# A change to a kernel

A Trainium2 kernel in raw Bass. Each change is traced through the code before it is run; then its result is given, and at the end why.

## The inputs

From the reference program:

~~~python
D_MODEL = 2048
BATCH = 1
SEQ = 512
DEPTH = 1
HEAD_DIM = 64
ATTN_GROUPS = ((128, 1), (512, 4), (2048, 16))
N_ATTN_GROUPS = len(ATTN_GROUPS)
ATTN_HEADS_PER_GROUP = 8
ATTN_HEADS = N_ATTN_GROUPS * ATTN_HEADS_PER_GROUP
ATTN_WIDTH = ATTN_HEADS * HEAD_DIM
ATTN_OUT_WIDTH = ATTN_HEADS_PER_GROUP * HEAD_DIM
ALIBI_MAX_BIAS = 8.0
RWKV_HEADS = 16
RWKV_WIDTH = RWKV_HEADS * HEAD_DIM
DECAY_LORA = 64
ICLR_LORA = 64
GATE_LORA = 160
N_DIRS = 2
N_BRANCHES = 2
RWKV_IN_WIDTH = 3 * RWKV_WIDTH + DECAY_LORA + ICLR_LORA + GATE_LORA
IN_WIDTH = 3 * ATTN_WIDTH + RWKV_IN_WIDTH + N_BRANCHES * D_MODEL
FFN_HIDDEN = -(-8 * D_MODEL // (3 * 256)) * 256
RMS_EPS = 1e-6
GN_EPS = 64e-5
L2_EPS = 1e-12
NEG_INF = -1e30
kernel_name = 'hybrid_dilated_attn_rwkv7_swiglu'
_drawn_inputs = setup_inputs
def setup_inputs(seed: int = 0) -> dict:
    key = jax.random.key(seed)
    ks = jax.random.split(key, 26)
    f32 = jnp.float32
    def nrm(k, shape, scale):
        return jax.random.normal(k, shape, f32) * scale
    L, C = DEPTH, RWKV_WIDTH
    ramp = jnp.linspace(-6.0, -1.0, C, dtype=f32)
    return {
        'x': nrm(ks[0], (BATCH, SEQ, D_MODEL), 1.0),
        'norm1_w': 1.0 + nrm(ks[1], (L, D_MODEL), 0.05),
        'w_in': nrm(ks[2], (L, D_MODEL, IN_WIDTH), D_MODEL ** -0.5),
        'b_gate': nrm(ks[3], (L, N_BRANCHES, D_MODEL), 0.1),
        'q_norm_w': 1.0 + nrm(ks[4], (L, HEAD_DIM), 0.05),
        'k_norm_w': 1.0 + nrm(ks[5], (L, HEAD_DIM), 0.05),
        'shift_mu_prev': jax.random.uniform(ks[6], (L, RWKV_IN_WIDTH), f32, 0.0, 0.5),
        'shift_mu_next': jax.random.uniform(ks[7], (L, RWKV_IN_WIDTH), f32, 0.0, 0.5),
        'decay_w0': ramp + nrm(ks[8], (L, N_DIRS, C), 0.1),
        'decay_w2': nrm(ks[9], (L, N_DIRS, DECAY_LORA, C), 0.5 * DECAY_LORA ** -0.5),
        'iclr_a0': nrm(ks[10], (L, N_DIRS, C), 0.1),
        'iclr_a2': nrm(ks[11], (L, N_DIRS, ICLR_LORA, C), 0.5 * ICLR_LORA ** -0.5),
        'gate_g2': nrm(ks[12], (L, GATE_LORA, C), GATE_LORA ** -0.5),
        'k_k': 0.85 + nrm(ks[13], (L, C), 0.05),
        'k_a': 1.0 + nrm(ks[14], (L, C), 0.05),
        'r_k': nrm(ks[15], (L, RWKV_HEADS, HEAD_DIM), 0.1),
        'ln_x_w': 1.0 + nrm(ks[16], (L, C), 0.05),
        'ln_x_b': nrm(ks[17], (L, C), 0.02),
        'w_branch_attn': nrm(ks[18], (L, ATTN_OUT_WIDTH, D_MODEL), ATTN_OUT_WIDTH ** -0.5),
        'w_branch_rwkv': nrm(ks[19], (L, C, D_MODEL), C ** -0.5),
        'w_out': nrm(ks[20], (L, D_MODEL, D_MODEL), D_MODEL ** -0.5),
        'norm2_w': 1.0 + nrm(ks[21], (L, D_MODEL), 0.05),
        'w_ffn_gate': nrm(ks[22], (L, D_MODEL, FFN_HIDDEN), D_MODEL ** -0.5),
        'w_ffn_up': nrm(ks[23], (L, D_MODEL, FFN_HIDDEN), D_MODEL ** -0.5),
        'w_ffn_down': nrm(ks[24], (L, FFN_HIDDEN, D_MODEL), FFN_HIDDEN ** -0.5),
    }
def setup_inputs(seed=0):
    import zlib
    import numpy as np
    out = dict(_drawn_inputs(seed))
    spreads = {}
    factors = {'b_gate': 4.112,
     'q_norm_w': 8.0,
     'k_norm_w': 8.0,
     'decay_w2': 4.689,
     'iclr_a0': 4.052,
     'k_k': 4.098,
     'k_a': 2.991,
     'ln_x_w': 3.573,
     'ln_x_b': 8.0}
    for name, (base, spread) in spreads.items():
        noise = np.random.default_rng([zlib.crc32(name.encode()), seed]).standard_normal(out[name].shape)
        drawn = base * np.exp(spread * noise) if base else spread * noise
        out[name] = __import__('jax').numpy.asarray(drawn.astype(out[name].dtype))
    for name, factor in factors.items():
        out[name] = (out[name] * factor).astype(out[name].dtype)
    return out
~~~

## The kernel

This version passes the check below. Parts that the changes do not touch are left out, as marked.

~~~python
from contextlib import ExitStack
import numpy as np
import concourse.bass as bass
from concourse import mybir
F32 = mybir.dt.float32
F32R = mybir.dt.float32r
ALU = mybir.AluOpType
ACT = mybir.ActivationFunctionType
AX = mybir.AxisListType
P = 128
SEQ, D_MODEL = 512, 2048
TT = SEQ // P
KD = D_MODEL // P
HEAD_DIM = 64
ATTN_GROUPS = ((128, 1), (512, 4), (2048, 16))
ATTN_HPG = 8
ATTN_HEADS = 24
ATTN_WIDTH = ATTN_HEADS * HEAD_DIM
RW = 1024
NPAIR = RW // P
# ... lines 21 to 25 left out
COL_RKV = 3 * ATTN_WIDTH
# ... lines 27 to 30 left out
ROW_ATTN, ROW_RKV = 0, 3 * ATTN_WIDTH
# ... lines 32 to 40 left out
NQ = 4
# ... lines 42 to 60 left out
def weight_stream(nc, ctx, g, tag=""):
# ... lines 62 to 69 left out
    g.out_stored = [nc.alloc_semaphore(f"out_stored{s}{tag}") for s in range(2)]
# ... lines 71 to 82 left out
    at = 0
# ... lines 84 to 98 left out
def products(pe, g, n, ks, bank, hi, lo, start=True, stop=True):
# ... lines 100 to 107 left out
    at = PARAMS[name][0] + i
# ... lines 109 to 128 left out
def attention_consts(pool, g, consts):
    pool.memset(g.sel[:, :, :], 0.0).then_inc(consts, 1)
    pool.wait_ge(consts, 1)
    pool.affine_select(out=g.sel[:, :, :], in_=g.sel[:, :, :], compare_op=ALU.not_equal, fill=1.0, base=0,
                       pattern=[[-1, ATTN_HPG], [0, HEAD_DIM]], channel_multiplier=1).then_inc(consts, 1)
    for j, (off, dil) in enumerate(((0, 1), (-64, 1), (-P, 1), (0, 4))):
        n = 2 * P if j < 3 else P
        pool.iota(g.dist[:, j, 0:n], base=off * dil, pattern=[[dil, n]], channel_multiplier=-dil,
                  allow_small_or_imprecise_dtypes=True).then_inc(consts, 1)
    pool.iota(g.dist[:, 4, 0:P], base=0, pattern=[[16, P]], channel_multiplier=-16,
              allow_small_or_imprecise_dtypes=True).then_inc(consts, 1)
    for gr in range(3):
        for h in range(ATTN_HPG):
            v = -2.0 ** (-8.0 * (gr * ATTN_HPG + h + 1) / ATTN_HEADS)
            pool.memset(g.slope[:, gr, h:h + 1], v).then_inc(consts, 1)
def attention_windows(pool, g, consts, dist_abs):
    pool.wait_ge(dist_abs, 2)
    pool.wait_ge(consts, 31)
    FAR = 1e33
    for j, off in enumerate((0, -64, -P, 0)):
        n = 2 * P if j < 3 else P
        v = g.dist[:, j, 0:n]
        for k, sg in enumerate((1, -1)):
            pool.affine_select(out=v, in_=v, compare_op=ALU.is_ge, fill=FAR, base=64 + sg * off,
                               pattern=[[sg, n]], channel_multiplier=-sg).then_inc(consts, 1)
            pool.wait_ge(consts, 31 + 2 * j + k + 1)
    v = g.dist[:, 4, 0:P].rearrange("p (n b) -> p n b", b=32)
    pool.affine_select(out=v, in_=v, compare_op=ALU.is_ge, fill=FAR, base=0,
                       pattern=[[-32, 4], [0, 32]], channel_multiplier=1).then_inc(consts, 1)
    pool.wait_ge(consts, 40)
    pool.affine_select(out=v, in_=v, compare_op=ALU.is_ge, fill=FAR, base=31,
                       pattern=[[32, 4], [0, 32]], channel_multiplier=-1).then_inc(consts, 1)
NUNIT = 2 * 2 * NCH
AHEAD = 4
# ... lines 163 to 169 stand in the diff
PRE_RAW, PRE_HI, PRE_LO = 4, 3, 2
HS = SEQ // 2
PE_SLOT = (("x1", "u"), ("ab", "v"), ("lx", "u"), ("ak", "v"), ("x3", "u"), ("av", "v"), ("qg", "u"),
           ("bk", "v"), ("yh", "u"), ("akv", "v"), ("ts", "u"))
GATE_SHARE = {"ab": 2, "ak": 2, "av": 3, "bk": 3, "akv": 3, "ts": 3}
DVE_SLOT = (("ab", "v"), ("xadd", "u"), ("ak", "v"), ("decays", "w"), ("qg", "u"), ("operands", "w"), ("state", "u"))
ACT_SLOT = (("x1", "u"), ("wx", "u"), ("ux", "u"), ("at", "v"), ("vt", "v"), ("bt", "v"), ("kt", "v"),
            ("exps", "w"), ("v", "w"), ("st", "u"), ("akv", "v"), ("y", "u"), ("bd", "w"))
SLOTS = range(-AHEAD - 1, NUNIT)
def tiles_before(slot):
    first, last, total = AHEAD + 1, NUNIT - AHEAD, KD * NGATE
    k = slot + first
    if k <= first:
        return KD * max(k, 0)
    ends = 13 * AHEAD
    if slot <= last:
        return KD * first + (total - KD * first - ends) * slot // last
    return min(total - ends + 13 * (slot - last), total)
def tiles_after(slot, name):
    names = list(GATE_SHARE)
    share = sum(GATE_SHARE[x] for x in names[:names.index(name) + 1])
    return tiles_before(slot) + (tiles_before(slot + 1) - tiles_before(slot)) * share // KD
def next_halves(slot):
    return [h for h in range(2 * NGATE) if tiles_before(slot + 1) <= KH * h < tiles_before(slot + 2)]
def slab_end(slot):
    c, done = divmod(tiles_before(slot), KD)
    return c, KD - done
SOON = 6
# ... lines 198 to 202 left out
def bonus_in(slot):
    b, odd = divmod(slot + AHEAD - 1, 2)
    return b if not odd and 0 <= b < 2 * NPAIR else None
def unit_at(slot, which):
    return slot + {"u": 0, "v": AHEAD, "w": AHEAD + 1}[which]
# ... lines 208 to 211 left out
def slot_counts(stages):
    counts, c = {}, 0
    for slot in SLOTS:
        for name, which in stages:
            n = unit_at(slot, which)
# ... lines 217 to 221 left out
def phase_scan(nc, g, a, zt, yt, nb, yb):
    w_in = a["w_in"].rearrange("l (k p) n -> (l p) k n", p=P)
    with ExitStack() as ctx:
# ... lines 225 to 227 left out
        bank = [ctx.enter_context(nc.psum_tensor(f"sbank{b}", [P, NQ, P], F32)) for b in range(6)]
# ... lines 229 to 253 left out
        made, taken_dve, taken_act = sem("scan_made"), sem("scan_taken_dve"), sem("scan_taken_act")
# ... lines 255 to 265 left out
        def place(n):
            it, s = divmod(n, 2)
            h, i = divmod(it, NCH)
# ... lines 269 to 286 left out
        with nc.Block() as block:
# ... lines 288 to 314 left out
            def _(sp):
                def load(n):
                    s, h, at = place(n)
                    rows = lambda base: zt[base + h * (NQ * P):base + (h + 1) * (NQ * P), at:at + CH].rearrange("(q p) c -> p q c", p=P)
                    for dst, base in ((sw_in, ROW_SW + s * RW), (kk_in, ROW_KK), (ic_in, ROW_IC + s * RW), (k_in, ROW_RKV + RW),
                                      (r_in, ROW_RKV), (v_in, ROW_RKV + 2 * RW)):
                        sp.dma_start(dst[:, :, :], rows(base)).then_inc(landed, 16)
                def weights(h):
# ... lines 323 to 325 left out
                    sp.dma_start(raw_half(w_raw, h), w_in[:, k:k + KH, COL_GATES + (c + EARLY_GATES) * P:COL_GATES + (c + EARLY_GATES + 1) * P]
                                 ).then_inc(w_landed[place_of(h, RING)], 16)
                def store_gate(c):
                    if c is not None:
                        row = ROW_MIX + (c + EARLY_GATES) * P
# ... lines 331 to 335 left out
                for slot in SLOTS:
# ... lines 337 to 339 left out
                    if 0 <= v < NUNIT:
                        it, s = divmod(v, 2)
# ... lines 342 to 362 left out
                    if slot % 2 and 0 <= slot + 1 < NUNIT:
# ... lines 364 to 367 left out
                        for s in S2:
                            n = 2 * it + s
                            if n >= 2:
                                sp.wait_ge(made, PE_AT["x3", n - 2])
# ... lines 372 to 393 left out
                    if u == NUNIT - AHEAD:
                        sp.wait_ge(made, PE_AT["bk", NUNIT - 1])
# ... lines 396 to 406 left out
            def _(act):
# ... lines 408 to 429 left out
                for slot in SLOTS:
# ... lines 431 to 434 left out
                    for name, which in ACT_SLOT:
                        n = unit_at(slot, which)
# ... lines 437 to 444 left out
                        if name == "x1":
                            act.wait_ge(made, PE_AT["x1", n])
                            act.copy(x1[:, :, :], bank[0][:, :, :]).then_inc(taken_act, 1)
                        elif name == "at":
                            act.wait_ge(made, PE_AT["av", n])
# ... lines 450 to 457 left out
                        elif name == "bt":
                            act.wait_ge(made, PE_AT["bk", n])
# ... lines 460 to 462 left out
                        elif name == "wx":
                            act.wait_ge(made, PE_AT["x3", n])
# ... lines 465 to 473 left out
                        elif name == "v":
                            act.wait_ge(landed, 96 * (n + 1))
                            if n >= 1:
                                act.wait_ge(made, PE_AT["av", n - 1])
                            act.copy(av[:, :, CH:P], ordered(v_in, s)).then_inc(taken_act, 1)
                        elif name == "bd":
                            act.wait_ge(taken_dve, DVE_AT["operands", n])
                            if n >= 1:
                                act.wait_ge(made, PE_AT["ak", n - 1])
# ... lines 483 to 489 left out
                        elif name == "akv":
                            act.wait_ge(made, PE_AT["akv", n])
                            compact(xar[st][:, :, 0:CH], bank[3], taken_act)
                        elif name == "y":
                            act.wait_ge(made, PE_AT["yh", n])
# ... lines 495 to 497 left out
                        elif name == "st":
                            act.wait_ge(made, PE_AT["yh", n])
# ... lines 500 to 506 left out
            def _(dve):
# ... lines 508 to 536 left out
                for slot in SLOTS:
# ... lines 538 to 541 left out
                    for name, which in DVE_SLOT:
                        n = unit_at(slot, which)
# ... lines 544 to 555 left out
                        if name == "ab":
                            dve.wait_ge(made, PE_AT["ab", n])
# ... lines 558 to 561 left out
                        elif name == "xadd":
                            dve.wait_ge(made, PE_AT["lx", n])
                            dve.tensor_tensor(xar[st][:, :, 0:P], xar[st][:, :, 0:P], bank[2][:, :, :], ALU.add).then_inc(taken_dve, 1)
                        elif name == "ak":
                            dve.wait_ge(made, PE_AT["ak", n])
# ... lines 567 to 585 left out
                        elif name == "qg":
                            dve.wait_ge(made, PE_AT["qg", n])
                            dve.tensor_tensor(qg[:, :, 0:CH], xar[st][:, :, P:3 * CH], bank[2][:, :, 0:CH], ALU.add)
                            dve.tensor_tensor(qg[:, :, CH:P], eyes, bank[2][:, :, CH:P], ALU.add).then_inc(taken_dve, 1)
                        elif name == "operands":
                            dve.wait_ge(taken_act, ACT_AT["exps", n])
                            dve.wait_ge(prep_chain, 4 * n + 4)
                            if n >= 1:
                                dve.wait_ge(made, PE_AT["bk", n - 1])
# ... lines 595 to 604 left out
                        elif name == "state":
                            dve.wait_ge(made, PE_AT["ts", n])
# ... lines 607 to 615 left out
            def _(pe):
                Q = range(NQ)
                def gate_tile(i, bonuses):
                    c, k = divmod(i, KD)
# ... lines 620 to 633 left out
                def stage(name, n, s, st):
# ... lines 635 to 698 left out
                    ins.then_inc(made, 1)
                bonuses = [0, 0]
                def sum_bonus(b, slot, taken):
                    pe.wait_ge(b_chain, 4 * b + 4)
                    pe.wait_ge(gate_taken, min(taken, NGATE))
                    pe.matmul(bonus_bank(slot)[:, 0:HS], g.head_ones[:, :], b_in[:, 0, :], start=True, stop=True).then_inc(b_summed, 1)
                for slot in SLOTS:
                    at, b = tiles_before(slot), bonus_in(slot)
                    c, left = slab_end(slot)
                    for name, which in PE_SLOT:
                        n = unit_at(slot, which)
                        if has_stage(name, n):
                            stage(name, n, n % 2, n % NSET)
                        if name == "akv" and b is not None and left < SOON:
                            sum_bonus(b, slot, c + 1)
                            bonuses[c % 2] = b + 1
                        if name in GATE_SHARE:
                            for at in range(at, tiles_after(slot, name)):
                                gate_tile(at, bonuses)
                            at = tiles_after(slot, name)
                        if name == "ak" and b is not None and left >= SOON:
                            sum_bonus(b, slot, c)
                            bonuses[(c + 1) % 2] = b + 1
def rsqrt_newton(eng_wait, dve, y, t, s):
    eng_wait(dve.reciprocal(y, y))
    eng_wait(dve.tensor_tensor(t, y, y, ALU.mult))
    eng_wait(dve.tensor_tensor(t, t, s, ALU.mult))
    eng_wait(dve.tensor_scalar(t, t, -0.5, 1.5, ALU.mult, ALU.add))
def windows(t):
    return min(max(P * t - 64, 0), SEQ - 2 * P)
Q0 = 3
# ... lines 730 to 737 stand in the diff
JOBS_A_SLOT = 4
LORA_JOBS = ([("w", z, p) for z in range(2) for p in range(NPAIR)] + [("a", z, p) for z in range(2) for p in range(NPAIR)]
             + [("g", 0, p) for p in range(NPAIR)])
NLOUT = 4
def att_unit(n):
# ... lines 743 to 749 stand in the diff
def job_row(j):
    kind, z, p = LORA_JOBS[j]
    return {"w": ROW_SW, "a": ROW_IC, "g": ROW_GATE}[kind] + z * RW + p * P
def slab_rows(x):
    if x < Q0:
        return LORA_COLUMNS[x], None
    if x >= G0:
# ... lines 757 to 763 stand in the diff
    return "shift" if x < Q0 or A0 <= x < G0 else "take"
# ... lines 765 to 771 stand in the diff
        stages.append(("job", j, 3))
    n, m = unit_in(s), unit_in(s - 1)
    if n is not None:
        stages.append(("scores", n, 3))
    if m is not None:
        if m % ATT_PER_PAIR == 0:
# ... lines 778 to 788 stand in the diff
    stages = []
    if 0 <= s - 1 < N_SLOT:
        stages.append((taking(s - 1), s - 1))
    if s - 2 in NORMS:
        stages.append(("floor", s - 2))
    if unit_in(s) is not None:
        stages.append(("soft", unit_in(s)))
    if s - 2 in NORMS:
# ... lines 797 to 813 stand in the diff
    stages = []
    n, m = unit_in(s), unit_in(s - 1)
    if n is not None and n % ATT_PER_PAIR == 0:
        stages.append(("by_residue", n // ATT_PER_PAIR))
    if m is not None and m % ATT_PER_PAIR == 0:
        stages += [("take_v0", m // ATT_PER_PAIR), ("take_v12", m // ATT_PER_PAIR)]
    if s - 2 in NORMS:
        stages.append(("root", s - 2))
    jobs = jobs_in(s)
    stages += [("job", j) for j in jobs[:2]]
    stages.append(("high", 2 * s + 3))
    stages += [("job", j) for j in jobs[2:]]
    if m is not None:
        stages.append(("take_p", m))
    if n is not None:
        stages.append(("exp", n))
    if s - 1 in NORMS:
        stages.append(("square", s - 1))
    if s == Q0:
# ... lines 833 to 839 stand in the diff
def pro_counts(stages):
    counts = {}
    for s in range(N_SLOT + 1):
        for st in stages(s):
            if st[0] not in ("high", "open"):
                counts[st[0], st[1]] = len(counts) + 1
    return counts
PE_DONE, DVE_DONE, ACT_DONE = (pro_counts(f) for f in (pro_pe, pro_dve, pro_act))
def phase_project(nc, g, a, zt, oat):
    w_in = a["w_in"].rearrange("l (k p) n -> (l p) k n", p=P)
    NP = ATTN_HPG // 2
    H = ATTN_HPG
    NH = 2 * N_SLOT
    with ExitStack() as ctx:
        sb = lambda n, s, d=F32: ctx.enter_context(nc.sbuf_tensor(n, s, d))
        ps = lambda n, s: ctx.enter_context(nc.psum_tensor(n, s, F32))
        sem = nc.alloc_semaphore
        w_lo, w_raw, w_hi = g.ring_lo, g.ring_raw, g.ring_hi
        out = [sb(f"slab_out{i}", [P, SEQ]) for i in range(NOUT)]
        sq_r, sq = two_faced(nc, ctx, "n_sq", [P, SEQ])
        floor, y, t_sb, kk_out = (sb(n, [P, SEQ]) for n in ("n_floor", "n_y", "n_t", "kk_out"))
        sq_hi, ones_r, sel_r = sb("n_sq_hi", [P, SEQ], F32R), sb("ones_r", [P, P], F32R), sb("sel_r", [ATTN_HPG, ATTN_HPG * HEAD_DIM], F32R)
        with ExitStack() as early:
            eb = lambda n, s, d=F32: early.enter_context(nc.sbuf_tensor(n, s, d))
            lout = eb("lout", [P, NLOUT, SEQ])
            rows_a, rows_b = eb("rows_a", [P, P]), eb("rows_b", [P, P])
            with nc.sbuf_tensor("x_tok", [P, TT, D_MODEL], F32) as x_tok:
                pass
            lora = eb("lora", [P, 3, SEQ])
# ... lines 869 to 882 left out
        u_all = [sb(f"u_all{i}", [P, NP, SEQ]) for i in range(3)]
# ... lines 884 to 886 left out
        pv_ps, heads_ps = ps("pv_ps", [P, SEQ]), ps("heads_ps", [P, SEQ])
        bank = [ps(f"slab_ps{i}", [P, SEQ]) for i in range(2)]
# ... lines 889 to 908 left out
        made, taken_dve, taken_act, chain = sem("pro_made"), sem("pro_taken_dve"), sem("pro_taken_act"), sem("pro_chain")
        w_landed = [sem(f"slab_w_landed{i}") for i in range(RING)]
        hi_ready, lo_ready, w_used = sem("slab_hi_ready"), sem("slab_lo_ready"), sem("slab_w_used")
        out_stored = [sem(f"slab_stored{i}") for i in range(NOUT)]
# ... lines 913 to 918 left out
        def rows(name, src, n):
# ... lines 920 to 922 left out
        rows("norm1", a["norm1_w"].rearrange("l (k p) -> (l k) p", p=P), KD)
        rows("norm2", a["norm2_w"].rearrange("l (k p) -> (l k) p", p=P), KD)
        rows("b_gate", a["b_gate"].rearrange("l b (k p) -> (l b k) p", p=P), 32)
        for nm, key in (("mu_prev", "shift_mu_prev"), ("mu_next", "shift_mu_next")):
            rows(nm, a[key][:, 0:26 * P].rearrange("l (k p) -> (l k) p", p=P), 26)
# ... lines 928 to 933 left out
        rows("w0", a["decay_w0"].rearrange("l z (k p) -> (l z k) p", p=P), 16)
        rows("a0", a["iclr_a0"].rearrange("l z (k p) -> (l z k) p", p=P), 16)
        for nm, key in (("k_k", "k_k"), ("k_a", "k_a"), ("lnw", "ln_x_w"), ("lnb", "ln_x_b")):
            rows(nm, a[key].rearrange("l (k p) -> (l k) p", p=P), 8)
        rows("r_k", a["r_k"].rearrange("l (k a) e -> (l k) (a e)", a=2), 8)
        def tokens(t, gr, i):
            if gr == 1:
                return t.rearrange("p (m r) -> p r m", r=4)[:, i, :]
            return t[:, i * P:(i + 1) * P]
        def raw_half(t, h):
            return t[:, (h % RING) * KH:(h % RING + 1) * KH, :]
        def hi_half(h):
            return w_hi[:, (h % (RING - 1)) * KH:(h % (RING - 1) + 1) * KH, :]
        def out_of(x):
            return out[(x - Q0) % NOUT]
        def norm_before(x):
            i = NORMS.index(x)
            return NORMS[i - 1] if i else None
        with nc.Block() as block:
            @block.sync
            def _(sp):
                def weights(h):
                    if h >= NH + PRE_RAW:
                        return
                    if h >= RING:
                        sp.wait_ge(w_used, h - RING + 1)
                    col, k = slab_rows(h // 2)[0], (h % 2) * KH
                    sp.dma_start(raw_half(w_raw, h), w_in[:, k:k + KH, col:col + P]).then_inc(w_landed[h % RING], 16)
                def load(dst, base, gr, j, signal):
                    row = ROW_ATTN + base + gr * H * HEAD_DIM + j * P
                    sp.dma_start(dst[gr][:, :], zt[row:row + P, :]).then_inc(signal, 16)
                def load_qk(gr, j):
                    load(q_sb, 0, gr, j, qk_landed[gr])
                    load(k_sb, ATTN_WIDTH, gr, j, qk_landed[gr])
                def load_v(gr, j):
# ... lines 969 to 975 stand in the diff
                        sp.wait_ge(taken_dve, DVE_DONE[finished(x), x])
                        sp.dma_start(zt[row:row + P, :], out_of(x)[:, :]).then_inc(out_stored[(x - Q0) % NOUT], 16)
                for t in range(TT):
                    sp.dma_start(x_tok[:, t, :], a["x"][0, t * P:(t + 1) * P, :]).then_inc(x_landed[t], 16)
                    if t == 0:
                        sp.wait_ge(zeroed, 2)
                        dst, src = row_loads[0]
                        sp.dma_start(dst, src).then_inc(norm1_landed, 16)
                for h in range(4):
                    weights(h)
                for dst, src in row_loads[1:]:
                    sp.dma_start(dst, src).then_inc(rows_landed, 16)
                for s in range(N_SLOT + 2):
                    weights(2 * s + 4)
                    if s == 2:
                        sp.wait_ge(turned, KD)
                        for dst, name in ((w_w, "decay_w2"), (w_a, "iclr_a2")):
                            for r in (slice(0, 64), slice(64, 128)):
                                sp.dma_start(dst[r, :, :], a[name][0].rearrange("z r n -> r z n")).then_inc(w2_landed, 16)
                        sp.dma_start(w_gate[:, :], a["gate_g2"][0, 0:P, :]).then_inc(w2_landed, 16)
                        for i in range(3):
                            sp.dma_start(w_tail[32 * i:32 * i + 32, :], a["gate_g2"][0, P:GATE_LORA, :]).then_inc(w2_landed, 16)
                    if finished(s - 3) == "unit":
                        store(s - 3)
# ... lines 1000 to 1007 stand in the diff
                        load_qk(0, 0)
                        for gr in (2, 1):
                            load_qk(gr, 0)
                            load_v(gr, 0)
                        load_v(0, 0)
                    if 0 <= j and j + 1 < NP:
                        if at == 1:
                            sp.wait_ge(taken_act, ACT_DONE["by_residue", j])
                            all_stored(j + 1)
# ... lines 1017 to 1028 stand in the diff
                        sp.wait_ge(taken_act, ACT_DONE["bend", 0])
                        for dst, r in ((x_w, slice(0, 64)), (x_a, slice(64, 128))):
                            for at in (0, 64):
                                sp.dma_start(dst[at:at + 64, :], lora[r, 0, :]).then_inc(lora_twice, 16)
                        for i in range(3):
                            sp.dma_start(x_tail[32 * i:32 * i + 32, :], lora[0:32, 2, :]).then_inc(lora_twice, 16)
                    if finished(s - 1) != "unit":
                        store(s - 1)
                    if s - 2 in NORMS and s - 2 >= A0:
# ... lines 1038 to 1044 stand in the diff
                    sp.wait_ge(out_stored[i], 16 * len(range(Q0 + i, N_SLOT, NOUT)))
                for h in range(NH + PRE_RAW - RING, NH + PRE_RAW):
                    sp.wait_ge(w_landed[h % RING], 16 * (h // RING + 1))
                sp.wait_ge(kk_stored, 16 * NPAIR)
                sp.wait_ge(oa_stored, 16 * NP)
            @block.gpsimd
            def _(pool):
                pool.memset(g.ident[:, :], 0.0).then_inc(const_ready, 1)
                pool.memset(g.head_ones[:, :], 1.0).then_inc(const_ready, 1)
                pool.memset(neg_half[:, :], -0.5).then_inc(const_ready, 1)
                pool.memset(g.all_ones[:, :], 1.0).then_inc(const_ready, 1)
                pool.wait_ge(const_ready, 4)
                pool.affine_select(out=g.ident[:, :], in_=g.ident[:, :], compare_op=ALU.not_equal, fill=1.0,
                                   base=0, pattern=[[-1, P]], channel_multiplier=1).then_inc(const_ready, 1)
                pool.affine_select(out=g.head_ones[:, 0:64], in_=g.head_ones[:, 0:64], compare_op=ALU.is_ge,
                                   fill=0.0, base=63, pattern=[[0, 64]], channel_multiplier=-1).then_inc(const_ready, 1)
                pool.affine_select(out=g.head_ones[:, 64:128], in_=g.head_ones[:, 64:128], compare_op=ALU.is_ge,
                                   fill=0.0, base=-64, pattern=[[0, 64]], channel_multiplier=1).then_inc(const_ready, 1)
                attention_consts(pool, g, att_consts)
                for t in range(TT):
                    pool.wait_ge(ms_ready, t + 1)
                    pool.tensor_tensor(rstd[:, t:t + 1], ms[:, t:t + 1], neg_half[:, t:t + 1], ALU.pow).then_inc(rstd_ready, 1)
                for h in range(NH + PRE_LO):
                    pool.wait_ge(hi_ready, h + 1)
                    pool.tensor_tensor(raw_half(w_lo, h), raw_half(w_raw, h), hi_half(h).bitcast(F32), ALU.subtract).then_inc(lo_ready, 1)
                    if h % 2 and (h - 5) // 2 in NORMS:
                        pool.wait_ge(taken_act, ACT_DONE["square", (h - 5) // 2])
                        pool.tensor_tensor(sq_r[:, :], sq[:, :], sq_hi[:, :].bitcast(F32), ALU.subtract).then_inc(sq_low, 1)
# ... lines 1073 to 1077 left out
            def _(act):
# ... lines 1079 to 1108 left out
                for s in range(N_SLOT):
                    for name, n in pro_act(s):
                        if name == "by_residue":
                            act.wait_ge(qk_landed[2], 48 * (n + 1))
                            if n:
                                act.wait_ge(made, PE_DONE["scores", ATT_PER_PAIR * n - 1])
# ... lines 1115 to 1118 left out
                        elif name == "take_v0":
                            act.wait_ge(made, PE_DONE["turn_v0", n])
                            act.copy(v_tok[0][:, :, :], pt_ps[:, 0:7, :]).then_inc(taken_act, 1)
                        elif name == "take_v12":
                            act.wait_ge(made, PE_DONE["turn_v12", n])
                            act.copy(v_tok[1][:, :, :], pt_ps[:, 0:4, :])
                            act.copy(v_tok[2][:, :, :], pt_ps[:, 4:8, :]).then_inc(taken_act, 1)
                        elif name == "root":
                            act.wait_ge(taken_dve, DVE_DONE["floor", n])
# ... lines 1128 to 1130 left out
                        elif name == "take_p":
                            act.wait_ge(made, PE_DONE["turn_p", n])
                            nb = 8 if att_unit(n)[1] == 0 else 4
                            act.copy(p_t[:, 0:nb, :], pt_ps[:, 0:nb, :]).then_inc(taken_act, 1)
                        elif name == "exp":
                            j, gr, e = att_unit(n)
                            nk = 2 * P if gr == 0 else P
                            act.wait_ge(taken_dve, DVE_DONE["soft", n])
# ... lines 1139 to 1142 left out
                        elif name == "square":
                            act.wait_ge(taken_dve, DVE_DONE[taking(n), n])
                            before = norm_before(n)
                            if before is not None:
                                act.wait_ge(made, PE_DONE["heads", before])
                            scale_k = param(g, "k_k", (n - A0) // 3) if n >= A0 else 1.0
                            act.activation(sq[:, :], out_of(n)[:, :], ACT.Square, scale=scale_k)
                            act.activation(sq_hi[:, :], out_of(n)[:, :], ACT.Square, scale=scale_k).then_inc(taken_act, 1)
                        elif name == "bend":
                            act.wait_ge(taken_dve, DVE_DONE["shift", 2])
# ... lines 1153 to 1179 left out
                        elif name == "job":
                            kind, z, p = LORA_JOBS[n]
                            src, dst = two_banks(sc_ps)[n % 2], lout[:, n % NLOUT, :]
                            act.wait_ge(made, PE_DONE["job", n])
# ... lines 1184 to 1189 left out
                        elif name == "exp_top":
                            act.wait_ge(taken_dve, DVE_DONE["less_top", n])
                            act.activation(m_row[n], m_row[n], ACT.Exp).then_inc(taken_act, 1)
            @block.vector
            def _(dve):
# ... lines 1195 to 1238 left out
                for s in range(N_SLOT + 1):
                    for name, n in pro_dve(s):
                        if name in ("shift", "take"):
                            dve.wait_ge(w_used, 2 * n + 2)
                            src, rows = bank[n % 2], P
                            if n >= Q0:
                                o = out_of(n)
                                if n >= Q0 + NOUT:
                                    dve.wait_ge(out_stored[(n - Q0) % NOUT], 16 * ((n - Q0) // NOUT))
                                    if n - NOUT in NORMS:
                                        dve.wait_ge(taken_dve, DVE_DONE["unit", n - NOUT])
                                ti = ((n - A0) % 3) * 8 + (n - A0) // 3
                            else:
                                o, ti, rows = lora[:, n, :], 24 + n, 32 if n == 2 else P
# ... lines 1253 to 1255 left out
                            r = slice(0, rows)
# ... lines 1257 to 1261 left out
                        elif name == "floor":
                            dve.wait_ge(made, PE_DONE["heads", n])
                            before = norm_before(n)
                            if before is not None:
                                dve.wait_ge(taken_dve, DVE_DONE["unit", before])
                            if n < A0:
# ... lines 1268 to 1270 left out
                        elif name == "unit":
# ... lines 1272 to 1274 left out
                            dve.wait_ge(taken_dve, DVE_DONE[taking(n), n])
                            if n < A0:
# ... lines 1277 to 1280 left out
                            p = (n - A0) // 3
# ... lines 1282 to 1305 left out
                        elif name == "soft":
                            j, gr, e = att_unit(n)
                            nk, h = 2 * P if gr == 0 else P, 2 * j + e
                            dve.wait_ge(made, PE_DONE["scores", n])
# ... lines 1310 to 1320 left out
                        elif name == "file":
                            j, gr, e = att_unit(n)
                            r = slice(64 * e, 64 * e + 64)
                            dve.wait_ge(made, PE_DONE["sum", n])
# ... lines 1325 to 1331 left out
                        elif name == "rows":
                            dve.wait_ge(made, PE_DONE["turn_rows", n])
# ... lines 1334 to 1338 left out
                        elif name == "less_top":
                            if n == 0:
                                dve.wait_ge(taken_dve, DVE_DONE["rows", 2])
# ... lines 1342 to 1360 left out
                        elif name == "weigh":
                            j, gr = divmod(n, 3)
                            u = [u_all[i][:, j, :] for i in range(3)]
                            dve.wait_ge(made, PE_DONE["spread", n])
                            ins = dve.tensor_tensor(u[gr], u[gr], four_banks[n % 4], ALU.mult)
                            if gr == 2:
                                link(ins)
                                dve.wait_ge(taken_dve, DVE_DONE["weigh", n - 1])
# ... lines 1369 to 1372 left out
            def _(pe):
                def tile(s, k):
                    h, kk = 2 * s + k // KH, k % KH
                    if k == 0 and s >= 2:
                        pe.wait_ge(taken_dve, DVE_DONE[taking(s - 2), s - 2])
# ... lines 1378 to 1395 left out
                        if k == 0 and t == TT - 1:
                            pe.wait_ge(scaled_act, 1)
                        if k == KD // 2 and t == TT - 1:
                            pe.wait_ge(scaled_dve, TT)
                        ins = pe.transpose(turn_banks[k % 2][:, t * P:(t + 1) * P], x_tok[:, t, k * P:(k + 1) * P], g.ident[:, :])
                    ins.then_inc(turned, 1)
                def vstarts(gr):
                    return [0, 64, 128, 192, 256, 320, 384] if gr == 0 else [P * i for i in range(4)]
                pe.wait_ge(const_ready, 5)
                pe.wait_ge(norm1_landed, 16)
                pe.transpose(heads_ps[:, 0:KD], rows_a[0:KD, :], g.ident[0:KD, 0:KD]).then_inc(par_turned, 1)
                turn_x(0)
                turn_x(1)
                for k in range(KD):
                    tile(0, k)
                    if k + 2 < KD:
                        turn_x(k + 2)
                pe.wait_ge(rows_landed, 16 * (len(row_loads) - 1))
                pe.wait_ge(low_ready, KD)
                pe.transpose(pv_ps[:, 0:P], rows_a[:, :], g.ident[:, :])
                pe.transpose(pv_ps[:, P:2 * P], rows_b[:, :], g.ident[:, :]).then_inc(par_turned, 1)
                for s in range(1, N_SLOT):
                    k = 0
                    for name, n, tiles in pro_pe(s):
                        ins = None
                        if name == "heads":
                            pe.wait_ge(sums_ready, 2)
                            pe.wait_ge(sq_low, NORMS.index(n) + 1)
# ... lines 1424 to 1429 stand in the diff
                            kind, z, p = LORA_JOBS[n]
                            o, c = two_banks(sc_ps)[n % 2], slice(p * P, (p + 1) * P)
                            pe.wait_ge(taken_dve, DVE_DONE["low", 4 if kind == "g" else 2])
                            if n >= 2:
                                pe.wait_ge(taken_act, ACT_DONE["job", n - 2])
                            if kind == "g":
                                pe.matmul(o, g_r[:, c], xg_hi[:, :], start=True, stop=False)
                                pe.matmul(o, g_hi[:, c], xg_lo[:, :], start=False, stop=False)
                                pe.matmul(o, tail_r[0:96, c], xt_r[0:96, :], start=False, stop=False)
                                ins = pe.matmul(o, g_hi[:, c], xg_hi[:, :], start=False, stop=True)
                            else:
                                w, x, x_lo = (w_r, xw_r, xw_lo) if kind == "w" else (a_r, xa_r, xa_lo)
                                pe.matmul(o, w[:, z, c], x_lo[:, :], start=True, stop=False)
                                ins = pe.matmul(o, w[:, z, c], x[:, :], start=False, stop=True)
                        elif name == "scores":
                            j, gr, e = att_unit(n)
                            r = slice(64 * e, 64 * e + 64)
                            if gr < 2:
                                pe.wait_ge(qk_landed[gr], 32 * (j + 1))
                            else:
                                pe.wait_ge(taken_act, ACT_DONE["by_residue", j])
                            if n >= 1:
                                pe.wait_ge(taken_dve, DVE_DONE["soft", n - 1])
                            else:
                                pe.wait_ge(taken_act, ACT_DONE["job", len(LORA_JOBS) - 1])
                            for t in range(4):
                                if gr == 0:
                                    w = windows(t)
# ... lines 1458 to 1461 left out
                        elif name == "turn_v0":
                            pe.wait_ge(v_landed, 32 * (n + 1))
                            if n:
                                pe.wait_ge(taken_act, ACT_DONE["take_p", ATT_PER_PAIR * n - 1])
                            for b, st in enumerate(vstarts(0)):
                                ins = pe.transpose(pt_ps[:, b, :], v_sb[0][:, st:st + P], g.ident[:, :])
                        elif name == "turn_v12":
# ... lines 1469 to 1472 left out
                        elif name == "turn_p":
                            j, gr, e = att_unit(n)
                            nb = 2 if gr == 0 else 1
                            pe.wait_ge(taken_act, max(ACT_DONE["exp", n],
                                                      ACT_DONE["take_v12", j] if n % ATT_PER_PAIR == 0 else ACT_DONE["take_p", n - 1]))
# ... lines 1478 to 1480 left out
                        elif name == "sum":
# ... lines 1482 to 1484 left out
                            if n >= 1:
                                pe.wait_ge(taken_dve, DVE_DONE["file", n - 1])
# ... lines 1487 to 1491 left out
                        elif name == "turn_rows":
                            if n == 0:
                                pe.wait_ge(taken_dve, DVE_DONE["file", N_ATT - 1])
                                pe.wait_ge(taken_act, ACT_DONE["take_p", N_ATT - 1])
# ... lines 1496 to 1498 left out
                        elif name == "spread":
                            j, gr = divmod(n, 3)
                            pe.wait_ge(taken_dve, DVE_DONE["weigh", n - 4] if n >= 4 else DVE_DONE["share", 0])
# ... lines 1502 to 1504 left out
                        if ins is not None:
                            ins.then_inc(made, 1)
# ... lines 1507 to 1555 left out
def phase_output(nc, g, a, zt, yt, oat, out):
# ... lines 1557 to 1562 left out
    KA, KB = ATTN_HPG * HEAD_DIM // P, RW // P
# ... lines 1564 to 1566 left out
    with ExitStack() as ctx:
        sem = nc.alloc_semaphore
        bank = [ctx.enter_context(nc.psum_tensor(f"f_bank{i}", [P, SEQ], F32)) for i in range(8)]
# ... lines 1570 to 1577 left out
        NP = NPAIR
        sums, y_back, bonus, gate = (g.act_plain[:, k * NP:(k + 1) * NP, :] for k in range(4))
# ... lines 1580 to 1586 left out
        gs, gy, gt = (y_back[0:2 * NP, k, :] for k in (4, 5, 6))
        to_heads = plain[:, KD + 4, 0:2 * NP * NP].rearrange("p (q h) -> p q h", h=2 * NP)
        from_heads = plain[0:2 * NP, KD + 2:KD + 4, :].rearrange("h a n -> h (a n)").rearrange("h (q c) -> h q c", c=P)
# ... lines 1590 to 1611 left out
        zb_landed = [sem(f"f_zb_landed{i}") for i in range(NP)]
        dg_ready, lifted, bg_ready = sem("g_dg_ready"), sem("g_lifted"), sem("g_bg_ready")
        xin_landed = [sem(f"f_xin_landed{i}") for i in range(NX)]
        out_stored = sem("f_out_stored")
# ... lines 1616 to 1670 left out
        with nc.Block() as block:
            @block.sync
            def _(sp):
# ... lines 1674 to 1688 left out
                def zb_load(p):
                    sp.wait_ge(go_ready, p + 1)
                    for m in (p, NP + p):
# ... lines 1692 to 1705 left out
                for p in range(NP):
# ... lines 1707 to 1713 left out
                def x_load(n):
                    c, t = divmod(n, TT)
# ... lines 1716 to 1720 left out
                for q in range(KD):
                    n = outp(q)
                    c, i = divmod(q, 4)
# ... lines 1724 to 1740 left out
                def right_load(n, x):
# ... lines 1742 to 1757 left out
                    b, c = divmod(n, 2)
# ... lines 1759 to 1762 left out
                for t in range(KF + BT):
# ... lines 1764 to 1766 left out
                    n, odd = divmod(t - BT + 1, 2)
# ... lines 1768 to 1773 left out
                for c in range(2):
                    for x in ("a11b11", "s3t3", "s4b22", "a22t4"):
                        for i in range(2):
# ... lines 1777 to 1779 left out
                            sp.dma_start(out[0, t * P:(t + 1) * P, cols * SEQ:(cols + 1) * SEQ].rearrange("p (m f) -> p m f", f=P),
                                         by_tokens(cols, t)).then_inc(out_stored, 16)
                sp.wait_ge(out_stored, 16 * KD)
            @block.tensor
            def _(pe):
# ... lines 1785 to 1802 left out
                def variance(p):
                    pe.wait_ge(gsq_ready, p + 1)
                    pe.matmul(bank[6][0:2 * NP, :], to_heads[:, p, :], gsq[p % 2], start=p == 0, stop=p == NP - 1).then_inc(var_made, 1)
# ... lines 1806 to 1818 left out
                for p in range(4, NP):
# ... lines 1820 to 1823 left out
                for p in range(NP):
# ... lines 1825 to 1829 left out
                pe.wait_ge(olo_ready, NP)
# ... lines 1831 to 1834 left out
                for q in range(KD):
                    st = outp(q)
                    c, i = divmod(q, 4)
# ... lines 1838 to 1881 left out
                def mult(n, x):
                    r = mult_unit(n, x)
                    b, c = divmod(n, 2)
# ... lines 1885 to 1934 left out
            def _(act):
# ... lines 1936 to 1945 left out
                def open_b(m):
                    act.wait_ge(zb_landed[m % NP], 32)
# ... lines 1948 to 1973 left out
                for p in range(6, NP):
# ... lines 1975 to 1980 left out
                for p in range(NP):
# ... lines 1982 to 1985 left out
                for p in range(NP):
# ... lines 1987 to 2082 left out
            def _(pool):
# ... lines 2084 to 2086 left out
                views = ((to_heads, [[2 * HEAD_DIM, NP], [-HEAD_DIM, 2 * NP]], 1),
                         (from_heads, [[2 * HEAD_DIM, NP], [1, P]], -HEAD_DIM))
# ... lines 2089 to 2111 left out
                for p in range(NP):
# ... lines 2113 to 2115 left out
                for p in range(NP):
# ... lines 2117 to 2151 left out
            def _(dve):
# ... lines 2153 to 2195 left out
                dve.wait_ge(var_made, NP)
                dve.tensor_scalar(gs, bank[6][0:2 * NP, :], 1.0 / HEAD_DIM, GN_EPS, ALU.mult, ALU.add).then_inc(gs_done, 1)
# ... lines 2198 to 2208 left out
                dve.wait_ge(dg_ready, NP)
                for p in range(NP):
# ... lines 2211 to 2227 left out
                for n in range(KD):
                    c, t = divmod(n, TT)
# ... lines 2230 to 2385 left out
def build(nc, a, out):
    g = Shared()
    with ExitStack() as ctx:
        zt = nc.dram_tensor("zt", [ROW_END, SEQ], F32, kind="Internal").ap()
# ... lines 2390 to 2397 left out
        oat = nc.dram_tensor("oat", [ATTN_HPG * HEAD_DIM // P, P, SEQ], F32, kind="Internal").ap()
        with ExitStack() as c1:
# ... lines 2400 to 2408 left out
            g.sel = c0.enter_context(nc.sbuf_tensor("sel", [ATTN_HPG, ATTN_HPG, HEAD_DIM], F32))
            g.slope = c0.enter_context(nc.sbuf_tensor("slope", [P, ROW_BYTES // 2 // (4 * ATTN_HPG), ATTN_HPG], F32))
# ... lines 2411 to 2415 left out
        n_oa = ATTN_HPG * HEAD_DIM // P
# ... lines 2417 to 2442 left out
~~~

## The check

Each version is built for the chip and then run in the instruction-level simulator with its race detector on. The run must end, and the outputs must be finite and agree with the reference within bounds. A version can fail by a data race, a semaphore race, a deadlock, NaN or inf, wrong values, a read of memory that it has not written, or a refusal by the build. The simulator fills memory that was never written with NaN and refuses most reads of bytes that still belong to an earlier tile.

## Change 1, to the kernel above

~~~diff
--- before.py
+++ after.py
@@ -163,7 +163,7 @@
 NSET = AHEAD + 1
 DECAY_SCALE = float(np.exp(np.float64(-0.5)))
 N_SLAB = 3 * NPAIR
-EARLY_GATES = 5
+EARLY_GATES = 3
 NGATE = 32 - EARLY_GATES
 KH = KD // 2
 RING = 5
@@ -730,8 +730,11 @@
 A0 = Q0 + 3 * (ATTN_HEADS // 2)
 G0 = A0 + N_SLAB
 N_SLOT = G0 + EARLY_GATES
+ATT0 = A0 - 2
+PAIR_ORDER = [ATTN_HPG // 2 * gr + j for j in range(ATTN_HPG // 2) for gr in range(3)]
 ATT_PER_PAIR = 6
 N_ATT = (ATTN_HPG // 2) * ATT_PER_PAIR
+TAIL = ATT0 + N_ATT
 NOUT = 3
 N_BC = 12
 NORMS = [x for x in range(Q0, G0) if (x - Q0) % 3 == 1 or ((x - Q0) % 3 == 0 and x < A0)]
@@ -743,7 +746,7 @@
     j, u = divmod(n, ATT_PER_PAIR)
     return j, u // 2, u % 2
 def unit_in(s):
-    return s - A0 if 0 <= s - A0 < N_ATT else None
+    return s - ATT0 if 0 <= s - ATT0 < N_ATT else None
 def jobs_in(s):
     i, off = divmod(s - (Q0 + 4), 3)
     return [] if off or i < 0 else list(range(JOBS_A_SLOT * i, min(JOBS_A_SLOT * i + JOBS_A_SLOT, len(LORA_JOBS))))
@@ -757,7 +760,8 @@
         return COL_GATES + (x - G0) * P, ROW_MIX + (x - G0) * P
     p, which = divmod(x - Q0, 3)
     if x < A0:
-        return which * ATTN_WIDTH + p * P, ROW_ATTN + which * ATTN_WIDTH + p * P
+        at = which * ATTN_WIDTH + PAIR_ORDER[p] * P
+        return at, ROW_ATTN + at
     p -= (A0 - Q0) // 3
     return COL_RKV + which * RW + p * P, ROW_RKV + which * RW + p * P
 def taking(x):
@@ -765,7 +769,7 @@
 def finished(x):
     return "unit" if x in NORMS and x < A0 else taking(x)
 def pro_pe(s):
-    stages = [("open", s, {A0: 4, G0 + 3: 5}.get(s, 2))]
+    stages = [("open", s, {ATT0: 4, TAIL + 3: 5}.get(s, 2))]
     if s - 2 in NORMS:
         stages.append(("heads", s - 2, 1))
     for j in jobs_in(s):
@@ -778,11 +782,11 @@
             j = m // ATT_PER_PAIR
             stages += [("turn_v0", j, 2), ("turn_v12", j, 2)]
         stages += [("turn_p", m, 5), ("sum", m, 0)]
-    if s == G0 + 1:
+    if s == TAIL + 1:
         stages += [("turn_rows", gr, 2) for gr in range(3)]
-    if s == G0 + 3:
+    if s == TAIL + 3:
         stages += [("spread", n, 2) for n in range(6)]
-    if s == G0 + 4:
+    if s == TAIL + 4:
         stages += [("spread", n, 2) for n in range(6, N_BC)]
     return stages
 def pro_dve(s):
@@ -797,17 +801,17 @@
         stages.append(("unit", s - 2))
     if unit_in(s - 1) is not None:
         stages.append(("file", unit_in(s - 1)))
-    if s == G0 + 1:
+    if s == TAIL + 1:
         stages += [("rows", gr) for gr in range(3)] + [("less_top", gr) for gr in range(3)]
     if s == Q0 + 1:
         stages += [("low", i) for i in range(3)]
     if s == Q0 + 4:
         stages += [("low", i) for i in (3, 4)]
-    if s == G0 + 2:
+    if s == TAIL + 2:
         stages.append(("share", 0))
-    if s == G0 + 3:
+    if s == TAIL + 3:
         stages += [("weigh", n) for n in range(6)]
-    if s == G0 + 4:
+    if s == TAIL + 4:
         stages += [("weigh", n) for n in range(6, N_BC)]
     return stages
 def pro_act(s):
@@ -833,7 +837,7 @@
         stages += [("bend", 0), ("round", 0)]
     if Q0 < s <= Q0 + 3:
         stages += [("round", i) for i in {1: (1, 2), 2: (3,), 3: (4,)}[s - Q0]]
-    if s == G0 + 1:
+    if s == TAIL + 1:
         stages += [("exp_top", gr) for gr in range(3)]
     stages.append(("high", 2 * s + 4))
     return stages
@@ -969,7 +973,7 @@
                     load(v_sb, 2 * ATTN_WIDTH, gr, j, v_landed if gr < 2 else qk_landed[2])
                 def all_stored(j):
                     for which in range(3):
-                        sp.wait_ge(out_stored[which], 16 * (2 * NP + j + 1))
+                        sp.wait_ge(out_stored[which], 16 * 3 * (j + 1))
                 def store(x):
                     if Q0 <= x < N_SLOT:
                         row = slab_rows(x)[1]
@@ -1000,8 +1004,8 @@
                     for j in jobs_in(s - 1):
                         sp.wait_ge(taken_act, ACT_DONE["job", j])
                         sp.dma_start(zt[job_row(j):job_row(j) + P, :], lout[:, j % NLOUT, :]).then_inc(l_stored[j % NLOUT], 16)
-                    j, at = divmod(s - A0, ATT_PER_PAIR)
-                    if s == A0 - 1:
+                    j, at = divmod(s - ATT0, ATT_PER_PAIR)
+                    if s == ATT0 - 1:
                         all_stored(0)
                         for i in range(NLOUT):
                             sp.wait_ge(l_stored[i], 16 * (len(LORA_JOBS) // NLOUT))
@@ -1017,12 +1021,12 @@
                             load_qk(2, j + 1)
                             load_v(2, j + 1)
                         elif at == 2:
-                            sp.wait_ge(made, max(PE_DONE["scores", s - A0 - 1], PE_DONE["turn_v12", j]))
+                            sp.wait_ge(made, max(PE_DONE["scores", s - ATT0 - 1], PE_DONE["turn_v12", j]))
                             load_qk(0, j + 1)
                             load_v(0, j + 1)
                             load_v(1, j + 1)
                         elif at == 4:
-                            sp.wait_ge(made, PE_DONE["scores", s - A0 - 1])
+                            sp.wait_ge(made, PE_DONE["scores", s - ATT0 - 1])
                             load_qk(1, j + 1)
                     weights(2 * s + 5)
                     if s == Q0:
@@ -1038,7 +1042,7 @@
                         row = ROW_KK + ((s - 2 - A0) // 3) * P
                         sp.wait_ge(taken_dve, DVE_DONE["unit", s - 2])
                         sp.dma_start(zt[row:row + P, :], kk_out[:, :]).then_inc(kk_stored, 16)
-                    for j in {G0 + 3: (0, 1), G0 + 4: (2, 3)}.get(s, ()):
+                    for j in {TAIL + 3: (0, 1), TAIL + 4: (2, 3)}.get(s, ()):
                         sp.wait_ge(taken_dve, DVE_DONE["weigh", 3 * j + 2])
                         sp.dma_start(oat[j], u_all[0][:, j, :]).then_inc(oa_stored, 16)
                 for i in range(NOUT):
@@ -1424,6 +1428,8 @@
                             before = norm_before(n)
                             if before is not None:
                                 pe.wait_ge(taken_dve, DVE_DONE["floor", before])
+                            if s > TAIL + 1:
+                                pe.wait_ge(taken_dve, DVE_DONE["rows", 2])
                             pe.matmul(heads_ps[:, :], ones_r[:, :], sq_r[:, :], start=True, stop=False)
                             ins = pe.matmul(heads_ps[:, :], ones_r[:, :], sq_hi[:, :], start=False, stop=True)
                         elif name == "job":
~~~

### Trace

1. The hunks in order.
 - `EARLY_GATES` goes from 5 to 3: `NGATE`, `N_SLOT`, the weight rings and the scan's gate schedule.
 - `ATT0`, `PAIR_ORDER` and `TAIL` are new.
 - `unit_in` counts from `ATT0`.
 - `slab_rows` permutes attention pairs: columns of `w_in` and rows of `zt`.
 - `pro_pe`, `pro_dve` and `pro_act` place the tail by `TAIL`: `turn_rows`, `rows`, `less_top`, `exp_top`, `share`, `spread`, `weigh`.
 - `all_stored` has new thresholds on `out_stored[0..2]`.
 - SP's loads and `oat` stores move to `ATT0` and `TAIL`.
 - PE `heads` gains a wait for `DVE_DONE["rows", 2]`, guarding `heads_ps`.

2. Constants. `A0` = 3 + 36 = 39 and `G0` = 39 + 24 = 63. `N_SLOT` was 68 and is now 66. `ATT0` = 37, `N_ATT` = 24, `TAIL` = 61. Before, the tail ran at 64 to 67, ending in slot `N_SLOT - 1`. Now it runs at 62 to 65, and 65 is again `N_SLOT - 1`. ACT's `range(N_SLOT)` drops nothing, because `pro_act(66)` holds only `high` entries.

3. Permutation. `PAIR_ORDER` = 0, 4, 8, 1, 5, 9, 2, 6, 10, 3, 7, 11, twelve entries for p = 0..11. The weight column and `zt` row both use `at`, so each slab lands in its natural row. `load` reads `base + gr * 512 + j * 128`, pair 4*gr + j. For j = 0 these are pairs 0, 4, 8, produced as p = 0, 1, 2. The printed parameter index uses `n - A0` for RWKV slabs only, which are not permuted. The q and k norm weights are per head dimension, the same for every head.

4. Do the loads wait for enough stores? Slab x uses `out[(x - 3) % 3]`, so semaphore `which` counts the q, k or v slabs in p order. Pair set j needs p up to 3j + 2, which is 3(j + 1) stores or 48(j + 1): 48, 96, 144, 192. The final 192 covers x = 36, 37, 38. DVE rewrites an `out` buffer only after `out_stored` reaches `16 * ((n - Q0) // NOUT)`, so two stores never share a semaphore in flight. This respects the Trainium skill's DMA warning about shared semaphores.

5. Can SP block itself? `all_stored(0)` at slot 36 needs x up to 11. At slot 38 (`at == 1`, j = 0) it needs x up to 20; at 44, x up to 29; at 50, x up to 38. x = 37 is stored at slot 40 by `store(s - 3)`, x = 38 at slot 39 by `store(s - 1)`. All precede slot 50.

6. LoRA jobs against attention. Jobs run at 7, 10, ..., 34, four each, forty in all. SP stores the last four at slot 35, then at 36 waits for `16 * (40 // 4)` = 160 on each `l_stored`. Only then does it load. PE's first `scores` at 37 waits for `ACT_DONE["job", 39]`, so `sc_ps` and buffers reusing LoRA space are free by completion.

7. Reloads. At slot 39, `s - ATT0 - 1` = 1, the last unit of group 0; at 41 it is 3, the last of group 1. For j = 1 the values are 7 and 9, and for j = 2 they are 13 and 15. Group 2 reloads after `by_residue` j.

8. Combined work at slot 38. It now holds `heads` of x = 36 together with `turn_v0` and `turn_v12`. Tiles: 2 + 1 + 3 + 4 + 5 = 15 of 16. ACT's `take_v0` waits on PE's `turn_v0`, which waits on loads issued at 36. PE `heads` needs `square` 36 from ACT slot 37. ACT then does `root` after DVE `floor`, which waits only on `heads`. DVE `soft` 1 waits on `scores` 1, which waits on `soft` 0. `turn_p` 0 waits on `exp` 0 from slot 37 and `take_v12`. No cycle appears. Slot `TAIL + 3` sums to 5 + 12 = 17, the same sum as at `G0 + 3`; the code spending it is left out and its slot composition is unchanged.

9. Does the tail collide with the last RWKV norm? The last norm is x = 61: `square` at 62, `heads` at 63. Formerly `turn_rows` came at 64, after it. Now `turn_rows` runs at 62, with its targets left out. If it writes `heads_ps`, two overlaps matter. The earlier read is `floor` 58 on DVE in slot 60. `turn_rows` waits for `DVE_DONE["file", 23]`, in slot 61, a larger count on the same `taken_dve`, so it covers `floor` 58. The later write, `heads` 61, has s = 63 > 62 and takes the new wait for `rows` 2. No other norm falls between, since x = 59 and 60 are outside `NORMS`.

10. Is the new wait a cycle? `rows` at DVE 62 waits on `turn_rows` at PE 62, before `heads` 61 in PE order. `less_top` and `exp_top` need only `rows`. DVE slot 63 runs `floor` 61, `unit` 61, then `share`. `root` 61 follows `exp_top` on ACT, which depends on `less_top` from slot 62. The wait closes.

11. `spread` at 64 writes `four_banks`. Spreads 0 to 3 wait for `share`, counted after `floor` 61, so `heads_ps` has been read. Later ones wait for `weigh` n - 4. The remaining hazard is scratch: `m_row` and the outputs of `rows` are left out. If they shared bytes with `floor`, `y` or `t_sb`, slot 63 would spoil them. They have separate names in what is printed, and the alias cannot be settled.

12. Ring ends. `NH` = 132. SP loads halves up to 135, limited by `NH + PRE_RAW`, and finally waits on halves 131 to 135, one per ring place. Slabs 66 and 67 map to gates 3 and 4, matching the scan's `c + EARLY_GATES`. The ring phase changes from 136 % 5 = 1 to 132 % 5 = 2; `place_of` is left out.

13. Scan schedule, with `CH` 64 from the half-tile slices and hence `NUNIT` 32. `total` = 464 and `tiles_before(slot)` = 80 + 332 * slot // 28, with steps of 11 or 12. At slot 28 it is 412, then four steps of 13 reach 464. `next_halves` stays at one or two per slot, and all 29 slabs finish.

14. Bonus placement. At slots 1 and 5, `left` is 5. Twelve tiles split cumulatively as 1, 3, 5, 7, 9, 12, so the slab ends before the `akv` sum. At slots 9 and 13, `left` is 6 and the step is 12. The sum is issued after `ak`'s tiles (3), but slab c + 1 begins at the seventh tile, inside `bk`'s tiles. Previously `left` 6 at slot 1 had step 11, with cumulative 6 at `bk`, so the next slab began after `akv`.

15. Could that earlier start deadlock? The take of the bonus is left out. Taken on DVE at or before `operands`, it needs at most the `bk` stage, which PE issues before `bk`'s tiles. A take placed behind `yh`, `akv` or `ts` would cycle. No printed line shows that.

16. Weighing. Row mapping, store counts, reload indices and tail order close. The riskiest access is `heads` 61 after `turn_rows`, closed by `pe.wait_ge(taken_dve, DVE_DONE["rows", 2])`. Unsettled are the scratch under `rows`, the ring phase and the bonus take. The forecast is a pass.

Verdict before the run: it passes the check (chance of passing: 72 in 100).

### Result

The version passed the check. It also gave the right result on a Trainium2 chip.

## Why change 1 passed

A near version failed with a data race:

~~~text
PsumBankConflict: PSUM bank conflict (core 0): PE WRITE(heads_ps) and the earlier DVE READ(heads_ps) both use PSUM bank 5, partitions 0-31, and nothing orders them: the earlier instruction is DVE instruction #493 and engine PE is only synchronized with DVE instructions through #487.
Prior Instruction I-3232 : DVE TensorCopy out=[dt.float32@p_sb1_plain_set+512:[[1024, 8], [1, 16], [16, 32]]] in=[dt.float32@heads_ps_set:[[512, 8], [1, 512]]]  update:S[pro_taken_dve]++1
[cut]
~~~

From that version to this one:

~~~diff
--- before.py
+++ after.py
@@ -1429,4 +1429,6 @@
                             if before is not None:
                                 pe.wait_ge(taken_dve, DVE_DONE["floor", before])
+                            if s > TAIL + 1:
+                                pe.wait_ge(taken_dve, DVE_DONE["rows", 2])
                             pe.matmul(heads_ps[:, :], ones_r[:, :], sq_r[:, :], start=True, stop=False)
                             ins = pe.matmul(heads_ps[:, :], ones_r[:, :], sq_hi[:, :], start=False, stop=True)
~~~

The change moves the attention tail ahead of the last RWKV norm. `TAIL` is 61, so `turn_rows` and `rows` run in slot 62. The last norm, x = 61, has its PE `heads` stage in slot 63. In the kernel before the change, `turn_rows` ran at `G0 + 1` = 64, after that `heads`, and `rows` waits for `turn_rows`, so PE's own order and that wait kept this pair apart.

`heads` 61 overwrites `heads_ps`. Its older wait, `DVE_DONE["floor", before]`, covers only `floor` 58 from slot 60, which says nothing about the `rows` copies. The near version's message names exactly this gap: a PE write of `heads_ps` against the earlier DVE TensorCopy I-3232 from `heads_ps` into `p_sb1_plain`. PE was synchronized through DVE instruction #487, while the read was #493. That the copy is a `rows` stage is likely: its body is left out, but the added wait removes the conflict.

The added lines `if s > TAIL + 1:` and `pe.wait_ge(taken_dve, DVE_DONE["rows", 2])` order the write after the last `rows` copy. No cycle follows, since `turn_rows` precedes `heads` 61 in PE order. The deciding rule is the PSUM skill page's: two engines on one bank and quadrant must be kept apart by a semaphore. The message applies it.

The trace in hindsight. The forecast was right. Steps 9 and 10 decided it.

Step 8 is false in "`floor`, which waits only on `heads`": `floor` 36 also waits for `DVE_DONE["unit", 34]`, done in slot 36. Step 10 is false in "`less_top` and `exp_top` need only `rows`": `exp_top` waits for `DVE_DONE["less_top", n]`. Step 13 is false in "stays at one or two per slot": `next_halves(31)` is empty, as `tiles_before(32)` and `tiles_before(33)` are both 464. All are harmless.

Step 9 guessed the `turn_rows` target; the near message supports `heads_ps`. The scratch of step 11, ring phase of step 12 and bonus take of step 15 rested on left-out lines; the pass shows no fault there, and the message shows the copy going to `p_sb1`.

To carry over. When a stage that borrows a shared PSUM bank is moved ahead of that bank's regular writer, check that the writer waits for the borrower's last read, since its old wait covers only its own previous consumer.
